# A change to a kernel

A Trainium2 kernel in raw Bass. Each change is traced through the code before it is run; then its result is given, and at the end why.

## The inputs

From the reference program:

~~~python
D_MODEL = 1024
BATCH = 1
SEQ = 512
DEPTH = 1
HEAD_DIM = 64
ROPE_THETA = 10000.0
NORM_EPS = 1e-6
NEG = -1e30
NSA_HEADS = 12
NSA_KV_GROUPS = 3
NSA_HPG = NSA_HEADS // NSA_KV_GROUPS
CMP_BLOCK = 32
CMP_STRIDE = 16
CMP_HIDDEN = 256
SLC_BLOCK = 64
SLC_TOPK = 16
WIN_SIZE = 512
SLC_Q_BLOCK = 64
WIN_Q_BLOCK = 128
DIL_PAIRS = ((128, 1), (512, 4), (2048, 16))
DIL_GROUPS = len(DIL_PAIRS)
DIL_HPG = 4
DIL_HEADS = DIL_GROUPS * DIL_HPG
DIL_NKEYS = max(w // d + 1 for w, d in DIL_PAIRS)
DIL_Q_BLOCK = 128
D_FF = 4 * D_MODEL
Q_A_COLS = NSA_HEADS * HEAD_DIM
KV_A_COLS = NSA_KV_GROUPS * HEAD_DIM
GATE_A_COLS = 3 * NSA_HEADS
QKV_B_COLS = DIL_HEADS * HEAD_DIM
IN_SIZES = (Q_A_COLS, KV_A_COLS, KV_A_COLS, KV_A_COLS, KV_A_COLS, KV_A_COLS, KV_A_COLS,
            GATE_A_COLS, QKV_B_COLS, QKV_B_COLS, QKV_B_COLS, D_MODEL, D_MODEL)
IN_COLS = sum(IN_SIZES)
SPLIT_POINTS = tuple(int(c) for c in np.cumsum(IN_SIZES)[:-1])
DEPTH_2 = 2
DIFF_HEADS = 4
SB_HEADS = 8
def setup_inputs(seed=0):
    out = dict(first_inputs(seed))
    for name, value in second_inputs(seed + 1).items():
        if name != "x":
            out[name + "_2"] = value
    return out
def setup_inputs(seed=0):
    import zlib
    import numpy as np
    out = dict(_drawn_inputs(seed))
    spreads = {}
    factors = {'norm1_g': 8.0,
     'q_norm_a': 8.0,
     'k_norm_cmp': 8.0,
     'k_norm_slc': 8.0,
     'k_norm_win': 8.0,
     'cmp_k_pos': 4.713,
     'q_norm_b': 8.0,
     'k_norm_b': 8.0,
     'norm2_g': 2.931,
     'norm_attn_2': 4.731,
     'b_gate_2': 8.0,
     'diff_lambda_2': 5.814,
     'diff_subln_2': 29.142,
     'norm_ffn_2': 4.293,
     'norm_final_2': 7.961}
    for name, (base, spread) in spreads.items():
        noise = np.random.default_rng([zlib.crc32(name.encode()), seed]).standard_normal(out[name].shape)
        drawn = base * np.exp(spread * noise) if base else spread * noise
        out[name] = __import__('jax').numpy.asarray(drawn.astype(out[name].dtype))
    for name, factor in factors.items():
        out[name] = (out[name] * factor).astype(out[name].dtype)
    return out
~~~

## The kernel

This version passes the check below. Parts that the changes do not touch are left out, as marked.

~~~python
from contextlib import ExitStack
import concourse.bass as bass
from concourse import mybir
F32 = mybir.dt.float32
F32R = mybir.dt.float32r
BF16 = mybir.dt.bfloat16
ALU = mybir.AluOpType
ACT = mybir.ActivationFunctionType
AX_X = mybir.AxisListType.X
P = 128
S = 512
D = 1024
QT = S // P
KT = D // P
HD = 64
HALF = HD // 2
EPS = 1e-6
BANK = 512
NEG = -1e30
CMP_HEADS = 4
# ... lines 21 to 24 left out
CMP_N, CMP_PAD, CMP_STRIDE, CMP_LEN = 31, 32, 16, 32
# ... lines 26 to 28 left out
RAW_RING, SPLIT_RING = 2, 3
# ... lines 30 to 34 left out
C_COS, C_SIN, C_COSC, C_SINC, C_VALID, C_ID = 0, 256, 512, 576, 640, 641
C_ALL = C_ID + P
M_ALL = N_MASK * P + QT * CMP_PAD
# ... lines 38 to 40 left out
        self.kts = max(p[5] + p[2] for p in pieces)
        self.width = max(p[6] + p[4] for p in pieces)
class Panel:
    def __init__(self, blocks, width, kts=None, rope=None, turn=False, twice=False, query=False, dest=None, tile0=0,
                 col=0, src=None, up=False, group=0, tiles=0, split_at=None):
        self.blocks, self.width, self.kts = blocks, width, kts
        self.rope, self.turn, self.twice, self.query = rope, turn, twice, query
        self.dest, self.tile0, self.col, self.src = dest, tile0, col, src
        self.up, self.group, self.tiles, self.split_at = up, group, tiles, split_at
def panel(pieces, kts=KT, row=0, **what):
# ... lines 51 to 53 left out
        at, ps = 0, []
# ... lines 55 to 59 left out
    return Panel(blocks, at, kts=kts, **what)
# ... lines 61 to 64 left out
    first = [
        ("norm", [], dict(gain="norm1")),
        ("proj", [
            panel([(w, qa, 512)], rope=G_QA, dest="qa", tile0=0, query=True),
            panel([(w, qa + 512, 256)], rope=G_QA, dest="qa", tile0=4, query=True),
            panel([(w, ks, 192)], rope=G_KS, dest="ks", tile0=0, twice=True),
# ... lines 71 to 77 left out
        ("turn", [], dict(src="y_nsa", tiles=6, tile0=0)),
# ... lines 79 to 84 left out
        ("turn", [], dict(src="y_dil", tiles=2, tile0=6)),
# ... lines 86 to 94 left out
    layer = [
        ("norm", [], dict(gain="norm_attn")),
        ("proj", [
            panel([(w, 0, 512)], rope=-1, dest="dq", tile0=0, query=True),
            panel([(w, 512, 512)], rope=-1, dest="dk", tile0=0),
            panel([(w, 1024, 512)], dest="dv", col=0)], dict(who="diff")),
        ("attend", [], dict(who="diff")),
        ("subln", [], {}),
        ("turn", [], dict(src="y_diff", tiles=4, tile0=0, gain="subln")),
# ... lines 104 to 108 left out
        ("turn", [], dict(src="y_diff", tiles=4, tile0=4)),
# ... lines 110 to 116 left out
    for kind, panels, how in first + layer:
# ... lines 118 to 120 left out
        for g, kts in enumerate(how["groups"]):
# ... lines 122 to 131 left out
def attention_units(who):
    units, sets = [], 0
    for i in range(QT):
# ... lines 135 to 147 left out
        if who == "dil":
            for h0 in range(0, DIL_HPG, 2):
                for g in range(DIL_GROUPS):
                    for hh in range(2):
                        j0 = max(0, i - 1) if g == 0 else 0
                        off, own = ((BAND, CAUSAL), (MOD4, MOD4C), (MOD16, MOD16C))[g]
                        units.append(dict(i=i, h=g * DIL_HPG + h0 + hh, br=g, set=sets, slot=g * 2 + hh, size=6, vd=HD,
                                          head0=h0, width=(i + 1 - j0) * P, j0=j0, nj=i + 1 - j0,
                                          masks=[((j - j0) * P, own if j == i else off) for j in range(j0, i + 1)]))
# ... lines 157 to 180 left out
def build(nc, A, out):
    first, layer = make_plan()
    stages = first + layer
# ... lines 184 to 189 stand in the diff
            for b in p.blocks:
                b.raw = len(blocks)
                b.spl, b.direct = n_split, n_direct
                if b.split:
                    n_split += 1
                else:
# ... lines 196 to 209 stand in the diff
            ropes = [p for p in panels if p.rope is not None]
            turns = [p for p in panels if p.rope is not None or p.turn]
            tiles = sum(turn_tiles(p) for p in turns)
            normed = [p for p in ropes if p.rope >= 0]
            a.update(staged=QT * len(panels), squares=len(normed), mean=len(normed), root=len(normed),
                     scaled=len(ropes), crossed=len(ropes), roped=len(ropes), turned_ps=tiles, turned=tiles)
# ... lines 216 to 244 left out
        spl = sum(b.split for p in panels for b in p.blocks)
        a.update(split_blocks=spl)
# ... lines 247 to 249 left out
    total, per_layer = {}, {}
    for n, st in enumerate(stages):
# ... lines 252 to 256 left out
    def value(st, name, n, loop):
        v = st[2]["base"].get(name, 0) + n
        return v if loop is None else v + loop * per_layer[name]
    with ExitStack() as ctx:
        def sb(name, shape, dt=F32, scope=ctx):
            return scope.enter_context(nc.sbuf_tensor(name, shape, dt))
        def sem(name):
            return ctx.enter_context(nc.semaphore(name))
        x_sb = sb("x_sb", [P, QT, D])
# ... lines 266 to 269 left out
        tables = sb("tables", [P, C_ALL])
        masks = sb("masks", [P, M_ALL], BF16)
        ident_b = sb("ident_b", [P, P], BF16)
        gains = sb("gains", [P, 6, HD])
        gcos, gsin = sb("gcos", [P, QT, HD]), sb("gsin", [P, QT, HD])
        small = sb("small", [P, 192])
        gcol = sb("gcol", [P, 4, KT])
        bgate = sb("bgate", [P, 2 * KT])
        sub_col = sb("sub_col", [P, 4])
# ... lines 279 to 284 left out
        ident = tables[:, C_ID:C_ID + P]
        def four(t):
            return [t[:, n, :] for n in range(4)]
        with ExitStack() as r:
            m_hi, m_lo = sb("m_hi", [P, KT, S], F32R, r), sb("m_lo", [P, KT, S], F32R, r)
        with ExitStack() as r:
# ... lines 291 to 299 stand in the diff
        with ExitStack() as r:
            sb("m_hi_six", [P, 6, S], F32, r)
            dil_pT = sb("dil_pT", [P, 2, BANK], F32, r)
# ... lines 303 to 339 left out
            stage_two = two_bufs[0]
        with ExitStack() as r:
            gate_T = sb("gate_T", [P, 16, S], F32, r)
# ... lines 343 to 358 stand in the diff
                 "acted out_ready cmp_den").split()
# ... lines 360 to 366 stand in the diff
                        stick=(None, None, stage_two))[st[2]["who"]]
        def of_blocks(n, scale, loop):
            return n * scale if loop is None else n * scale + loop * (per_layer_blocks * scale)
        def view(ring, slot, b):
            return ring[:, slot, 0:b.kts * b.width].rearrange("p (k n) -> p k n", k=b.kts)
# ... lines 372 to 383 left out
        class Splitter:
            def __init__(self, eng, which):
                self.eng, self.which, self.next = eng, which, 0
            def upto(self, st, n, loop):
                while self.next < min(n, st[2]["spl_ahead"]):
                    b = split_list[self.next]
                    slot = b.spl % SPLIT_RING
                    n_el = b.kts * b.width
                    if self.which == "hi":
                        self.eng.wait_ge(landed[b.raw % RAW_RING], landing(b, loop))
                        if b.spl >= SPLIT_RING:
                            self.eng.wait_ge(products, of_blocks(b.spl - SPLIT_RING + 1, 4, loop))
                        nc.scalar.activation(w_hi[:, slot, 0:n_el], raw[:, b.raw % RAW_RING, 0:n_el],
                                             ACT.Copy).then_inc(w_hi_ready, 1)
                    else:
                        self.eng.wait_ge(w_hi_ready, of_blocks(b.spl + 1, 1, loop))
                        nc.vector.tensor_tensor(w_lo[:, slot, 0:n_el], raw[:, b.raw % RAW_RING, 0:n_el],
                                                w_hi[:, slot, 0:n_el].bitcast(F32),
                                                ALU.subtract).then_inc(w_lo_ready, 1)
                    self.next += 1
        def last_block(p):
            return p.blocks[-1].spl
        def bank_count(p, q, loop):
            n = 4 * last_block(p) + q + 1
# ... lines 408 to 415 stand in the diff
            return (lambda t: sub_col[:, 1:2]) if st[2].get("gain") == "subln" else None
        def bufs(who):
            return dict(nsa=nsa_bufs, dil=dil_bufs, diff=two_bufs, stick=two_bufs)[who]
        def evac(eng, st, loop, units, t, pT, copy, args, name):
            u = units[t]
            eng.wait_ge(sm["probs_turned"], value(st, "probs_turned", t + 1, loop))
            if t >= 4:
                eng.wait_ge(sm["outs"], value(st, "outs", t - 3, loop))
            n = slice(0, u["nj"] * P)
# ... lines 425 to 431 stand in the diff
                    if prev is not None and prev.split:
                        sp.wait_ge(w_lo_ready, of_blocks(prev.spl + 1, 1, loop))
                    elif prev is not None:
                        sp.wait_ge(direct_used, prev.direct + 1)
                    dst = raw[:, b.raw % RAW_RING, 0:b.kts * b.width].rearrange("p (k n) -> p k n", k=b.kts)
# ... lines 437 to 442 left out
            with sp.Fori(0, LAYERS) as loop:
                loads(blocks[layer_block0:], loop)
            sp.wait_ge(stored, 16 * QT)
        @block.scalar
# ... lines 447 to 459 stand in the diff
                    nc.scalar.activation(hi[:, tile0 + t, :], ps[t % 8][:, :], ACT.Copy,
                                         scale=1.0 if gain is None else gain(t)).then_inc(sm["split_hi"], 1)
            def proj(st, loop):
# ... lines 463 to 466 left out
                def finish(p, tp):
                    for c in range(turn_tiles(p)):
                        act.wait_ge(sm["turned_ps"], value(st, "turned_ps", tp + c + 1, loop))
# ... lines 470 to 479 left out
                for k, p in enumerate(panels):
# ... lines 481 to 486 left out
                        act.wait_ge(sm["turned_ps"], value(st, "turned_ps", tp + turn_tiles(pending), loop))
                    for i in range(QT):
                        act.wait_ge(products, bank_count(p, i, loop))
                        b = ps[p.set + i]
                        if p.dest == "nsa_v":
                            nc.scalar.activation(v_nsa[:, i, :], b[:, 0:384], ACT.Copy)
                            ins = nc.scalar.activation(g_nsa[:, i, :], b[:, 384:420], ACT.Sigmoid)
# ... lines 494 to 509 left out
                    if roped:
                        n_roped += 1
                        if p.rope >= 0:
# ... lines 513 to 515 left out
                            nc.scalar.activation(small[:, 32:32 + n], small[:, 0:n], ACT.Sqrt).then_inc(sm["root"], 1)
# ... lines 517 to 520 left out
            def compress(st, loop):
# ... lines 522 to 525 left out
                for n in range(CMP_HEADS):
                    r = slice(n * CMP_PAD, (n + 1) * CMP_PAD)
                    ins = nc.scalar.activation(vc[r, :, n, :], ps[5][r, 0:192].rearrange("p (g d) -> p g d", g=3),
                                               ACT.Copy)
                ins.then_inc(sm["cmp_v"], 1)
                act.wait_ge(sm["mean"], value(st, "mean", 1, loop))
                nc.scalar.activation(small[0:96, 1:2], small[0:96, 1:2], ACT.Sqrt).then_inc(sm["root"], 1)
                act.wait_ge(sm["turned_ps"], value(st, "turned_ps", 1, loop))
                for n in range(2):
                    r = slice(n * HD, (n + 1) * HD)
                    ins = nc.scalar.activation(kc_T[r, :, n, :],
                                               ps[6][r, 0:96].rearrange("p (g c) -> p g c", g=3), ACT.Copy)
                ins.then_inc(sm["turned"], 1)
            def attend(st, loop):
                who = st[2]["who"]
# ... lines 541 to 546 stand in the diff
                    if s < len(units):
                        u = units[s]
                        W, o = u["width"], u["set"]
                        src = ps[s % 4][:, 0:W]
# ... lines 551 to 563 left out
                        else:
                            if u["slot"] == 0 and u["before"] is not None:
                                act.wait_ge(sm["combined"], value(st, "combined", u["before"] + 1, loop))
                            act.wait_ge(sm["negmax"], value(st, "negmax", s + 1, loop))
                            nc.scalar.activation(probs[:, s % 4, 0:W], src, ACT.Exp,
                                                 bias=negmax_t[:, u["place"], u["slot"]:u["slot"] + 1],
                                                 accum_out=den_t[:, u["place"], u["slot"]:u["slot"] + 1]
# ... lines 571 to 598 left out
            def add(st, loop):
                for p in st[1]:
                    spl.upto(st, last_block(p) + SPLIT_RING, loop)
            def ffn(st, loop):
                gated = st[2]["gated"]
                m = 0
                for k, p in enumerate(st[1]):
# ... lines 606 to 608 left out
                    for q in range(p.tiles + 1):
# ... lines 610 to 616 left out
                        if q >= 1:
                            t = m + q - 1
                            act.wait_ge(sm["mixed"], value(st, "mixed", t + 1, loop))
                            nc.scalar.activation(m_hi[:, p.tile0 + q - 1, :], hid_m[:, t % 2, :],
                                                 ACT.Copy).then_inc(sm["split_hi"], 1)
                    m += p.tiles
            def stage(st, loop):
                kind = st[0]
                if kind == "norm":
                    norm(st, loop)
                    turn(st, loop, h_hi, KT, 0, lambda t: gain_col(st)[:, t:t + 1])
                elif kind == "turn":
                    turn(st, loop, m_hi, st[2]["tiles"], st[2]["tile0"], turn_gain(st))
# ... lines 630 to 654 stand in the diff
        @block.gpsimd
        def _(pool):
            def proj(st, loop):
                stage_s, stage_t, stage_u = staging(st)
                n_sq = n_rope = staged = 0
                for k, p in enumerate(st[1]):
# ... lines 661 to 668 left out
                    if p.rope >= 0:
                        n_sq += 1
                        nc.gpsimd.tensor_tensor(stage_t[:, :, 0:p.width], stage_s[:, :, 0:p.width],
                                                stage_s[:, :, 0:p.width], ALU.mult).then_inc(sm["squares"], 1)
                    n_rope += 1
                    pool.wait_ge(sm["scaled"], value(st, "scaled", n_rope, loop))
# ... lines 675 to 681 left out
            def attend(st, loop):
                units, _ = attention_units("stick")
                probs = bufs("stick")[0]
                for s, u in enumerate(units):
                    W = u["width"]
# ... lines 687 to 689 left out
            def mix(st, loop):
                for t in range(8):
                    pool.wait_ge(sm["parts"], value(st, "parts", t + 1, loop))
                    nc.gpsimd.tensor_tensor(part_a[:, t % 2, :], part_a[:, t % 2, :], part_b[:, t % 2, :],
                                            ALU.add).then_inc(sm["mixed"], 1)
                    pool.wait_ge(sm["split_hi"], value(st, "split_hi", t + 1, loop))
                    nc.gpsimd.tensor_tensor(h_lo[:, t, :], part_a[:, t % 2, :], h_hi[:, t, :].bitcast(F32),
                                            ALU.subtract).then_inc(sm["split_lo"], 1)
            def ffn(st, loop):
                t = 0
                for p in st[1]:
                    if not p.up:
                        continue
                    for q in range(p.tiles):
                        pool.wait_ge(sm["split_hi"], value(st, "split_hi", t + 1, loop))
                        nc.gpsimd.tensor_tensor(m_lo[:, p.tile0 + q, :], hid_m[:, t % 2, :],
                                                m_hi[:, p.tile0 + q, :].bitcast(F32),
                                                ALU.subtract).then_inc(sm["split_lo"], 1)
                        t += 1
            def stage(st, loop):
                f = dict(proj=proj, attend=attend, mix=mix, ffn=ffn).get(st[0])
                if f and not (st[0] == "attend" and st[2]["who"] != "stick") and not (st[0] == "proj" and st[2]["who"] == "stick"):
                    f(st, loop)
                    pool.drain().then_inc(stage_end, 1)
# ... lines 714 to 739 stand in the diff
                               A["lam_inits"][bass.ds(loop, 1)].to_broadcast([P, 2])).then_inc(col_in, 16)
                pool.dma_start(lam_in[:, :],
                               A["diff_lambda_2"][bass.ds(loop, 1)].rearrange("a r d -> a (r d)").to_broadcast(
# ... lines 743 to 749 stand in the diff
            def turn(st, loop, hi, lo, tiles, tile0, gain):
                for t in range(tiles):
                    dve.wait_ge(sm["split_hi"], value(st, "split_hi", t + 1, loop))
                    nc.vector.scalar_tensor_tensor(lo[:, tile0 + t, :], ps[t % 8][:, :],
                                                   1.0 if gain is None else gain(t),
# ... lines 755 to 773 stand in the diff
                for k, p in enumerate(st[1]):
                    spl.upto(st, last_block(p) + SPLIT_RING, loop)
                    staged += QT
                    if p.rope is None:
                        if p.turn:
# ... lines 779 to 817 left out
                        dve.sem_inc(sm["scaled"], 1)
# ... lines 819 to 823 left out
                        dve.wait_ge(sm["turned_ps"], value(st, "turned_ps", tiles, loop))
# ... lines 825 to 880 left out
            def combine(st, loop, who, u, half):
# ... lines 882 to 954 left out
                nc.vector.tensor_tensor(y, y, parts[:, 256:384], ALU.add)
            def attend(st, loop):
                who = st[2]["who"]
                units, sets = attention_units(who)
                pT = bufs(who)[1]
# ... lines 960 to 965 stand in the diff
                    dve.drain()
                    nc.vector.tensor_reduce(small[:, 0:2], prod, AX_X, ALU.add).then_inc(sm["lam_dots"], 1)
                    dve.wait_ge(sm["lam_exps"], value(st, "lam_exps", 1, loop))
                    nc.vector.tensor_tensor(sub_col[:, 3:4], small[:, 3:4], small[:, 2:3], ALU.subtract)
# ... lines 970 to 1032 left out
            def mix(st, loop):
                for k, p in enumerate(st[1]):
                    spl.upto(st, last_block(p) + SPLIT_RING, loop)
                    dve.wait_ge(products, bank_count(p, 3, loop))
                    for q in range(2):
                        t = 2 * k + q
                        if t >= 2:
                            dve.wait_ge(sm["split_lo"], value(st, "split_lo", t - 1, loop))
                        nc.vector.tensor_tensor(part_a[:, t % 2, :], ps[bank_set(k) + q][:, :], gate_T[:, t, :],
                                                ALU.mult)
                        nc.vector.tensor_tensor(part_b[:, t % 2, :], ps[bank_set(k) + 2 + q][:, :],
                                                gate_T[:, 8 + t, :], ALU.mult).then_inc(sm["parts"], 1)
            def add_panel(st, k, p, loop):
                for i in range(QT):
                    dve.wait_ge(products, bank_count(p, i, loop))
                    xs = x_sb[:, i, p.col:p.col + BANK]
                    nc.vector.tensor_tensor(xs, xs, ps[bank_set(k) + i][:, :], ALU.add).then_inc(sm["added"], 1)
            def add(st, loop):
                for k, p in enumerate(st[1]):
                    spl.upto(st, last_block(p) + SPLIT_RING, loop)
                    add_panel(st, k, p, loop)
            def ffn(st, loop):
                gated = st[2]["gated"]
                m = 0
# ... lines 1057 to 1064 stand in the diff
                        dve.wait_ge(products, bank_count(p, 3, loop))
                    for q in range(p.tiles):
                        t = m + q
                        if t >= 2:
                            dve.wait_ge(sm["split_lo"], value(st, "split_lo", t - 1, loop))
# ... lines 1070 to 1080 left out
            def stage(st, loop):
                kind = st[0]
                if kind == "norm":
                    norm(st, loop)
                    turn(st, loop, h_hi, h_lo, KT, 0, lambda t: gain_col(st)[:, t:t + 1])
                elif kind == "turn":
                    turn(st, loop, m_hi, m_lo, st[2]["tiles"], st[2]["tile0"], turn_gain(st))
# ... lines 1088 to 1116 stand in the diff
            def turn(st, loop, src, tiles):
                for t in range(tiles):
# ... lines 1119 to 1128 stand in the diff
                for q in range(outs):
                    for k in range(b.kts):
                        kt = k_at + k
# ... lines 1132 to 1136 left out
                        else:
                            o = ps[base + q][:, :]
                            ops = ((hi[:, k, n], x_hi[:, kt, :]), (hi[:, k, n], x_lo[:, kt, :]),
                                   (lo[:, k, n], x_hi[:, kt, :]))
                        for e, (l, r) in enumerate(ops):
# ... lines 1142 to 1150 stand in the diff
            def proj(st, loop):
                stage_s, stage_t, stage_u = staging(st)
                tiles, staged, ropes, pending = 0, 0, 0, None
                released = {}
                def turn_panel(p):
# ... lines 1156 to 1160 left out
                    for c in range(turn_tiles(p)):
                        if c >= 4:
                            pe.wait_ge(sm["turned"], value(st, "turned", tiles - 3, loop))
                        for i in range(QT):
                            src = stage_u[:, i, c * P:(c + 1) * P]
                            ins = nc.tensor.transpose(ps[p.set + c % 4][:, i * P:(i + 1) * P], src, ident)
                        ins.then_inc(sm["turned_ps"], 1)
# ... lines 1168 to 1309 left out
            def mix(st, loop):
                for k, p in enumerate(st[1]):
# ... lines 1312 to 1314 left out
                    for b in p.blocks:
# ... lines 1316 to 1318 left out
                        parts = [(0, 0, cut), (2, cut, KT)]
                        parts = [(o, max(a, k_at), min(e, k_at + b.kts), a, e) for o, a, e in parts]
                        parts = [x for x in parts if x[1] < x[2]]
                        for o, ka, kb, a, e in parts:
                            for q in range(2):
                                n = slice(q * P, (q + 1) * P)
                                for kt in range(ka, kb):
# ... lines 1326 to 1328 left out
                                    for m, (l, r) in enumerate(ops):
                                        ins = nc.tensor.matmul(ps[base + o + q][:, :], l, r,
                                                               start=(kt == a and m == 0),
                                                               stop=(kt == e - 1 and m == 2))
                                ins.then_inc(products, 4 // (2 * len(parts)))
                        k_at += b.kts
            def add(st, loop):
                for k, p in enumerate(st[1]):
                    gemm(st, p, bank_set(k), h_hi, h_lo, True, loop)
            def ffn(st, loop):
                done = {"up": 0, "down": 0}
                readers = []
                for k, p in enumerate(st[1]):
                    if k >= 2:
                        pe.wait_ge(sm[readers[k - 2][0]], value(st, *readers[k - 2], loop))
                    if p.up:
                        done["up"] += p.tiles
# ... lines 1346 to 1359 stand in the diff
                    dict(proj=proj, compress=compress, attend=attend, gates=gates, mix=mix, add=add,
                         ffn=ffn)[kind](st, loop)
                if kind == "subln":
# ... lines 1363 to 1371 stand in the diff
                for st in layer:
                    stage(st, loop)
def shape_tables():
# ... lines 1375 to 1381 left out
    tables = np.zeros((P, C_ALL), np.float32)
# ... lines 1383 to 1387 left out
    tables[0:96, C_COSC:C_COSC + HD] = np.tile(c, (3, 1))
    tables[0:96, C_SINC:C_SINC + HD] = np.tile(s, (3, 1))
# ... lines 1390 to 1397 left out
    masks = np.concatenate([np.where(m, 0.0, NEG) for m in seen], 1).astype(np.float32)
# ... lines 1399 to 1401 left out
    return dict(tables=tables, masks=masks, lam_inits=lam)
# ... lines 1403 to 1417 left out
~~~

## The check

Each version is built for the chip and then run in the instruction-level simulator with its race detector on. The run must end, and the outputs must be finite and agree with the reference within bounds. A version can fail by a data race, a semaphore race, a deadlock, NaN or inf, wrong values, a read of memory that it has not written, or a refusal by the build. The simulator fills memory that was never written with NaN and refuses most reads of bytes that still belong to an earlier tile. The race detector takes semaphore waits and drains, with what follows from them, as order. Queue order serves between TensorE's matmuls and transposes, except in the row-tile case below; on another engine it does not order a compute instruction's write after an earlier compute instruction's read, whatever the distance. It also counts as data races, when nothing orders them, two engines on one PSUM bank and 32-partition quadrant, reads included; two matmuls from different row tiles of one tiling mode into one bank and quadrant; and two Pool instructions in which different Q7 cores both read or both write the same 16 partitions, the cores being counted from each operand's start partition. A wait on an engine's compute instruction covers its earlier compute instructions. Most reads of SBUF or PSUM bytes last written under another tensor's name are refused, padding included.

## Change 1, to the kernel above

~~~diff
--- before.py
+++ after.py
@@ -184,6 +184,7 @@
     blocks, n_split, n_direct = [], 0, 0
     layer_block0 = None
     for n, (kind, panels, how) in enumerate(stages):
+        how["follows"] = stages[n - 1][0] if n else None
         if n == len(first):
             layer_block0 = len(blocks)
         for p in panels:
@@ -196,14 +197,15 @@
                     n_direct += 1
                 blocks.append(b)
         last = n == len(first) - 1 or n == len(stages) - 1 or stages[n + 1][0] == "compress"
-        how["spl_ahead"] = n_split + (0 if last else SPLIT_RING)
+        before_norm = not last and stages[n + 1][0] == "norm"
+        how["spl_ahead"] = n_split + (0 if last else SPLIT_RING - 1 if before_norm else SPLIT_RING)
     per_layer_blocks = len(blocks) - layer_block0
     assert per_layer_blocks % (RAW_RING * SPLIT_RING) == 0 and len(first) > 0
     def adds(stage):
         kind, panels, how = stage
         a = dict(stage_end=4)
         if kind == "norm":
-            a.update(squares=QT, mean=1, root=1, scaled=QT, turned_ps=KT, split_hi=KT, split_lo=KT)
+            a.update(squares=QT, mean=QT, root=QT, scaled=QT, turned_ps=KT, split_hi=KT, split_lo=KT)
         if kind == "turn":
             a.update(turned_ps=how["tiles"], split_hi=how["tiles"], split_lo=how["tiles"])
         if kind == "proj":
@@ -291,9 +293,6 @@
             stage_s, stage_t = sb("stage_s", [P, QT, BANK], F32, r), sb("stage_t", [P, QT, BANK], F32, r)
             stage_u = sb("stage_u", [P, QT, BANK], F32, r)
         with ExitStack() as r:
-            h_nat = sb("h_nat", [P, QT, D], F32, r)
-            square_junk = sb("square_junk", [P, D], F32, r)
-        with ExitStack() as r:
             nsa_bufs = (sb("nsa_probs", [P, 4, BANK], F32, r), four(sb("nsa_pT", [P, 4, BANK], F32, r)),
                         sb("nsa_parts", [P, 512], F32, r))
             cmp_x = sb("cmp_x", [P, NSA_GROUPS, P], F32, r)
@@ -343,16 +342,17 @@
             part_a, part_b = sb("part_a", [P, 2, S], F32, r), sb("part_b", [P, 2, S], F32, r)
         with ExitStack() as r:
             act_out, hid_m = sb("act_out", [P, 2, S], F32, r), sb("hid_m", [P, 2, S], F32, r)
+            square_junk, root_diag = sb("square_junk", [P, D], F32, r), sb("root_diag", [P, QT, P], F32, r)
             g_final, out_sb = sb("g_final", [P, D], F32, r), sb("out_sb", [P, QT, D], F32, r)
         with ExitStack() as r:
             mask_f = sb("mask_f", [P, M_ALL], F32, r)
         ps = [ctx.enter_context(nc.psum_tensor(f"bank{b}", [P, BANK], F32)) for b in range(8)]
-        x_in, consts_in, col_in = sem("x_in"), sem("consts_in"), sem("col_in")
+        x_in = [sem(f"x_in{i}") for i in range(QT)]
+        consts_in, more_in, gain_in, col_in = sem("consts_in"), sem("more_in"), sem("gain_in"), sem("col_in")
         landed = [sem(f"landed{i}") for i in range(RAW_RING)]
         w_hi_ready, w_lo_ready, products, direct_used = (sem("w_hi_ready"), sem("w_lo_ready"), sem("products"),
                                                          sem("direct_used"))
         stage_end = sem("stage_end")
-        setup = sem("setup")
         names = ("squares mean root scaled turned_ps turned split_hi split_lo staged crossed roped hidden_ps hidden "
                  "gate_arg gate_sig cmp_ps cmp_v cmp_bias scores probs probs_turned pT_act pT_dve outs combined "
                  "stick_scan stick_weights negmax lse_gap lse_exp lam_dots lam_exps gated parts mixed added "
@@ -360,7 +360,7 @@
         sm = {n: sem(n) for n in names}
         sm["stage_end"] = stage_end
         sm["direct_used"] = direct_used
-        stored = sem("stored")
+        stored, final_in = sem("stored"), sem("final_in")
         block = ctx.enter_context(nc.Block())
         def staging(st):
             return dict(nsa=(stage_s, stage_t, stage_u), dil=stage_dil, diff=(stage_s, stage_t, stage_u),
@@ -408,8 +408,7 @@
             return n if loop is None else n + loop * (4 * per_layer_blocks)
         def bank_set(k):
             return 4 * (k % 2)
-        CONST_LOADS = 14
-        LAYER_LOADS = 6
+        CONST_LOADS, MORE_LOADS, LAYER_LOADS = 2, 12, 5
         def gain_col(st):
             return gcol[:, dict(norm1=0, norm2=1, norm_attn=2, norm_ffn=3)[st[2]["gain"]], :]
         def turn_gain(st):
@@ -425,7 +424,8 @@
             copy(pT[t % 4][:, n], ps[4 + t % 2][:, n], *args).then_inc(sm[name], 1)
         @block.sync
         def _(sp):
-            sp.dma_start(x_sb[:, :, :], A["x"][0].rearrange("(i p) n -> p i n", p=P)).then_inc(x_in, 16)
+            for i in range(QT):
+                sp.dma_start(x_sb[:, i, :], A["x"][0, i * P:(i + 1) * P, :]).then_inc(x_in[i], 16)
             def loads(bs, loop):
                 for b in bs:
                     prev = blocks[b.raw - RAW_RING] if b.raw >= RAW_RING else None
@@ -447,13 +447,25 @@
         def _(act):
             spl = Splitter(act, "hi")
             def norm(st, loop):
-                for i in range(QT):
+                for i in range(QT + 1):
+                    if i < QT:
+                        if st is first[0]:
+                            act.wait_ge(x_in[i], 16)
+                        else:
+                            act.wait_ge(sm["added"], value(st, "added", i + 1 - QT, loop))
+                        if i:
+                            act.wait_ge(sm["squares"], value(st, "squares", i, loop))
+                        nc.scalar.activation(square_junk[:, :], x_sb[:, i, :], ACT.Square,
+                                             accum_out=small[:, i:i + 1]).then_inc(sm["squares"], 1)
                     if i:
-                        act.wait_ge(sm["squares"], value(st, "squares", i, loop))
-                    nc.scalar.activation(square_junk[:, :], x_sb[:, i, :], ACT.Square,
-                                         accum_out=small[:, i:i + 1]).then_inc(sm["squares"], 1)
-                act.wait_ge(sm["mean"], value(st, "mean", 1, loop))
-                nc.scalar.activation(small[:, 4:8], small[:, 4:8], ACT.Sqrt).then_inc(sm["root"], 1)
+                        act.wait_ge(sm["mean"], value(st, "mean", i, loop))
+                        nc.scalar.activation(small[:, 3 + i:4 + i], small[:, 3 + i:4 + i],
+                                             ACT.Sqrt).then_inc(sm["root"], 1)
+                spl.upto(st, st[2]["spl_ahead"], loop)
+                if st is first[0]:
+                    act.wait_ge(consts_in, CONST_LOADS * 16)
+                if st is layer[0]:
+                    act.wait_ge(gain_in, loop * 16 + 16)
             def turn(st, loop, hi, tiles, tile0, gain):
                 for t in range(tiles):
                     act.wait_ge(sm["turned_ps"], value(st, "turned_ps", t + 1, loop))
@@ -541,6 +553,7 @@
                 units, sets = attention_units(who)
                 probs, pT, parts = bufs(who)
                 if who == "diff":
+                    act.wait_ge(col_in, loop * (16 * LAYER_LOADS) + 16 * LAYER_LOADS)
                     act.wait_ge(sm["lam_dots"], value(st, "lam_dots", 1, loop))
                     nc.scalar.activation(small[:, 2:4], small[:, 0:2], ACT.Exp).then_inc(sm["lam_exps"], 1)
                 for s in range(len(units) + LAG_OUT):
@@ -630,25 +643,28 @@
                 else:
                     dict(proj=proj, compress=compress, attend=attend, subln=subln, gates=gates, mix=mix, add=add,
                          ffn=ffn)[kind](st, loop)
+                act.drain().then_inc(stage_end, 1)
                 spl.upto(st, st[2]["spl_ahead"], loop)
-                act.drain().then_inc(stage_end, 1)
-                act.wait_ge(sm["stage_end"], value(st, "stage_end", 4, loop))
-            act.wait_ge(x_in, 16)
-            act.wait_ge(consts_in, CONST_LOADS * 16)
-            act.wait_ge(setup, 1)
+                if kind not in ("add", "ffn"):
+                    act.wait_ge(sm["stage_end"], value(st, "stage_end", 4, loop))
+            act.dma_start(tables[:, :], A["tables"]).then_inc(consts_in, 16)
+            act.dma_start(gcol[:, 0, :], A["norm1_g"][0].rearrange("(k p) -> p k", p=P),
+                          allow_slow_non_contiguous=True).then_inc(consts_in, 16)
             for st in first:
                 stage(st, None)
             with act.Fori(0, LAYERS) as loop:
-                act.wait_ge(col_in, loop * (16 * LAYER_LOADS) + 16 * LAYER_LOADS)
                 for st in layer:
                     stage(st, loop)
-            for i in range(QT):
+            for i in range(QT + 1):
+                if i < QT:
+                    act.wait_ge(sm["added"], total["added"] + per_layer["added"] + i + 1 - QT)
+                    if i:
+                        act.wait_ge(sm["squares"], total["squares"] + per_layer["squares"] + i)
+                    nc.scalar.activation(square_junk[:, :], x_sb[:, i, :], ACT.Square,
+                                         accum_out=small[:, i:i + 1]).then_inc(sm["squares"], 1)
                 if i:
-                    act.wait_ge(sm["squares"], total["squares"] + per_layer["squares"] + i)
-                nc.scalar.activation(square_junk[:, :], x_sb[:, i, :], ACT.Square,
-                                     accum_out=small[:, i:i + 1]).then_inc(sm["squares"], 1)
-            act.wait_ge(sm["mean"], total["mean"] + per_layer["mean"] + 1)
-            nc.scalar.activation(small[:, 4:8], small[:, 4:8], ACT.Sqrt).then_inc(sm["root"], 1)
+                    act.wait_ge(sm["mean"], total["mean"] + per_layer["mean"] + i)
+                    nc.scalar.activation(small[:, 3 + i:4 + i], small[:, 3 + i:4 + i], ACT.Sqrt).then_inc(sm["root"], 1)
             for i in range(QT):
                 act.wait_ge(sm["out_ready"], i + 1)
                 act.dma_start(out[0, i * P:(i + 1) * P, :], out_sb[:, i, :]).then_inc(stored, 16)
@@ -714,26 +730,25 @@
                 else:
                     pool.sem_inc(stage_end, 1)
                 pool.wait_ge(sm["stage_end"], value(st, "stage_end", 4, loop))
-            pool.dma_start(tables[:, :], A["tables"]).then_inc(consts_in, 16)
-            pool.dma_start(mask_f[:, :], A["masks"]).then_inc(consts_in, 16)
+            pool.dma_start(mask_f[:, :], A["masks"]).then_inc(more_in, 16)
             for n, g in enumerate(("q_norm_a", "k_norm_cmp", "k_norm_slc", "k_norm_win", "q_norm_b", "k_norm_b")):
-                pool.dma_start(gains[:, n, :], A[g].to_broadcast([P, HD])).then_inc(consts_in, 16)
-            for n, g in enumerate(("norm1_g", "norm2_g")):
-                pool.dma_start(gcol[:, n, :], A[g][0].rearrange("(k p) -> p k", p=P),
-                               allow_slow_non_contiguous=True).then_inc(consts_in, 16)
+                pool.dma_start(gains[:, n, :], A[g].to_broadcast([P, HD])).then_inc(more_in, 16)
+            pool.dma_start(gcol[:, 1, :], A["norm2_g"][0].rearrange("(k p) -> p k", p=P),
+                           allow_slow_non_contiguous=True).then_inc(more_in, 16)
             for n, g in enumerate(("cmp_k_pos", "cmp_v_pos")):
                 pool.dma_start(pos_col[:, n, :],
                                A[g][0].rearrange("(k l) d -> (l d) k", l=2),
-                               allow_slow_non_contiguous=True).then_inc(consts_in, 16)
+                               allow_slow_non_contiguous=True).then_inc(more_in, 16)
             for n, g in enumerate(("cmp_k_w2", "cmp_v_w2")):
                 pool.dma_start(w2_sb[:, n, :, :],
-                               A[g][0].rearrange("(k p) n -> p k n", p=P)).then_inc(consts_in, 16)
-            pool.wait_ge(consts_in, CONST_LOADS * 16)
+                               A[g][0].rearrange("(k p) n -> p k n", p=P)).then_inc(more_in, 16)
             for st in first:
                 stage(st, None)
             with pool.Fori(0, LAYERS) as loop:
-                for dst, src in ((gcol[:, 2, :], "norm_attn_2"), (gcol[:, 3, :], "norm_ffn_2"),
-                                 (bgate[:, :], "b_gate_2"), (sub_col[:, 0:1], "diff_subln_2")):
+                pool.dma_start(gcol[:, 2, :], A["norm_attn_2"][bass.ds(loop, 1)].rearrange("a (k p) -> p (a k)", p=P),
+                               allow_slow_non_contiguous=True).then_inc(gain_in, 16)
+                for dst, src in ((gcol[:, 3, :], "norm_ffn_2"), (bgate[:, :], "b_gate_2"),
+                                 (sub_col[:, 0:1], "diff_subln_2")):
                     pool.dma_start(dst, A[src][bass.ds(loop, 1)].rearrange("a (k p) -> p (a k)", p=P),
                                    allow_slow_non_contiguous=True).then_inc(col_in, 16)
                 pool.dma_start(lam_init[:, :],
@@ -743,7 +758,7 @@
                                    [P, 4 * HD])).then_inc(col_in, 16)
                 for st in layer:
                     stage(st, loop)
-            pool.dma_start(g_final[:, :], A["norm_final_2"].unsqueeze(0).to_broadcast([P, D])).then_inc(consts_in, 16)
+            pool.dma_start(g_final[:, :], A["norm_final_2"].unsqueeze(0).to_broadcast([P, D])).then_inc(final_in, 16)
         @block.vector
         def _(dve):
             spl = Splitter(dve, "lo")
@@ -755,19 +770,27 @@
                                                    hi[:, tile0 + t, :].bitcast(F32), ALU.mult,
                                                    ALU.subtract).then_inc(sm["split_lo"], 1)
             def norm(st, loop):
-                dve.wait_ge(sm["squares"], value(st, "squares", QT, loop))
-                nc.vector.tensor_scalar(small[:, 4:8], small[:, 0:4], 1.0 / D, EPS, ALU.mult,
-                                        ALU.add).then_inc(sm["mean"], 1)
-                dve.wait_ge(sm["root"], value(st, "root", 1, loop))
-                nc.vector.reciprocal(small[:, 0:4], small[:, 4:8])
-                dve.drain()
                 for i in range(QT):
-                    nc.vector.tensor_scalar(h_nat[:, i, :], x_sb[:, i, :], small[:, i:i + 1], None,
-                                            ALU.mult).then_inc(sm["scaled"], 1)
+                    a, b, c = (small[:, o + i:o + i + 1] for o in (0, 4, 8))
+                    dve.wait_ge(sm["squares"], value(st, "squares", i + 1, loop))
+                    nc.vector.tensor_scalar(b, a, 1.0 / D, EPS, ALU.mult, ALU.add).then_inc(sm["mean"], 1)
+                    dve.wait_ge(sm["root"], value(st, "root", i + 1, loop))
+                    nc.vector.reciprocal(c, b)
+                    if st is first[0] and i == 0:
+                        dve.wait_ge(consts_in, CONST_LOADS * 16)
+                    dve.drain()
+                    nc.vector.tensor_scalar(root_diag[:, i, :], ident, c, None, ALU.mult).then_inc(sm["scaled"], 1)
+                spl.upto(st, st[2]["spl_ahead"], loop)
+                if st is layer[0]:
+                    dve.wait_ge(gain_in, loop * 16 + 16)
             def proj(st, loop):
                 stage_s, stage_t, stage_u = staging(st)
                 n_root, n_rope, staged, tiles, now, prev = 0, 0, 0, 0, None, None
                 if st is first[1]:
+                    dve.wait_ge(more_in, MORE_LOADS * 16)
+                    nc.vector.tensor_copy(ident_b[:, :], ident)
+                    nc.vector.tensor_copy(masks[:, :], mask_f[:, :])
+                    dve.drain()
                     nc.vector.memset(cmp_in[:, :, S - 1:S + 16], 0.0)
                     nc.vector.memset(kc_T[:, :, :, :], 0.0)
                     nc.vector.memset(vc[:, :, :, :], 0.0)
@@ -960,6 +983,7 @@
                 for s, u in enumerate(units):
                     u["at"] = s
                 if who == "diff":
+                    dve.wait_ge(col_in, loop * (16 * LAYER_LOADS) + 16 * LAYER_LOADS)
                     lam = lam_in[:, :].rearrange("p (a b d) -> p a b d", a=2, b=2)
                     prod = bufs(who)[2][:, 0:2 * HD].rearrange("p (a d) -> p a d", a=2)
                     nc.vector.tensor_tensor(prod, lam[:, :, 0, :], lam[:, :, 1, :], ALU.mult)
@@ -1057,8 +1081,6 @@
                 for k, p in enumerate(st[1]):
                     spl.upto(st, last_block(p) + SPLIT_RING, loop)
                     if not p.up:
-                        if k and not st[1][k - 1].up and st[1][k - 1].group != p.group:
-                            pass
                         add_panel(st, k, p, loop)
                         continue
                     if gated:
@@ -1088,29 +1110,24 @@
                 else:
                     dict(proj=proj, compress=compress, attend=attend, subln=subln, gates=gates, mix=mix, add=add,
                          ffn=ffn)[kind](st, loop)
+                dve.drain().then_inc(stage_end, 1)
                 spl.upto(st, st[2]["spl_ahead"], loop)
-                dve.drain().then_inc(stage_end, 1)
                 dve.wait_ge(sm["stage_end"], value(st, "stage_end", 4, loop))
-            dve.wait_ge(x_in, 16)
-            dve.wait_ge(consts_in, CONST_LOADS * 16)
-            nc.vector.tensor_copy(ident_b[:, :], ident)
-            nc.vector.tensor_copy(masks[:, :], mask_f[:, :])
-            dve.drain().then_inc(setup, 1)
             for st in first:
                 stage(st, None)
             with dve.Fori(0, LAYERS) as loop:
-                dve.wait_ge(col_in, loop * (16 * LAYER_LOADS) + 16 * LAYER_LOADS)
                 for st in layer:
                     stage(st, loop)
-            dve.wait_ge(sm["squares"], total["squares"] + per_layer["squares"] + QT)
-            nc.vector.tensor_scalar(small[:, 4:8], small[:, 0:4], 1.0 / D, EPS, ALU.mult,
-                                    ALU.add).then_inc(sm["mean"], 1)
-            dve.wait_ge(sm["root"], total["root"] + per_layer["root"] + 1)
-            nc.vector.reciprocal(small[:, 0:4], small[:, 4:8])
-            dve.drain()
-            dve.wait_ge(consts_in, CONST_LOADS * 16 + 16)
             for i in range(QT):
-                nc.vector.scalar_tensor_tensor(out_sb[:, i, :], x_sb[:, i, :], small[:, i:i + 1], g_final[:, :],
+                a, b, c = (small[:, o + i:o + i + 1] for o in (0, 4, 8))
+                dve.wait_ge(sm["squares"], total["squares"] + per_layer["squares"] + i + 1)
+                nc.vector.tensor_scalar(b, a, 1.0 / D, EPS, ALU.mult, ALU.add).then_inc(sm["mean"], 1)
+                dve.wait_ge(sm["root"], total["root"] + per_layer["root"] + i + 1)
+                nc.vector.reciprocal(c, b)
+                if i == 0:
+                    dve.wait_ge(final_in, 16)
+                dve.drain()
+                nc.vector.scalar_tensor_tensor(out_sb[:, i, :], x_sb[:, i, :], c, g_final[:, :],
                                                ALU.mult, ALU.mult).then_inc(sm["out_ready"], 1)
         @block.tensor
         def _(pe):
@@ -1119,10 +1136,16 @@
                     if t >= 8:
                         pe.wait_ge(sm["split_lo"], value(st, "split_lo", t - 7, loop))
                     for i in range(QT):
-                        if st[0] == "norm" and t == 0:
-                            pe.wait_ge(sm["scaled"], value(st, "scaled", i + 1, loop))
                         ins = nc.tensor.transpose(ps[t % 8][:, i * P:(i + 1) * P], src[:, i, t * P:(t + 1) * P], ident)
                     ins.then_inc(sm["turned_ps"], 1)
+            def turn_normed(st, loop):
+                for i in range(QT):
+                    pe.wait_ge(sm["scaled"], value(st, "scaled", i + 1, loop))
+                    for t in range(KT):
+                        ins = nc.tensor.matmul(ps[t][:, i * P:(i + 1) * P], x_sb[:, i, t * P:(t + 1) * P],
+                                               root_diag[:, i, :], start=True, stop=True)
+                        if i == QT - 1:
+                            ins.then_inc(sm["turned_ps"], 1)
             def multiply(p, b, k_at, base, x_hi, x_lo, natural, loop, outs=4, width=None, begin=None, end=None, inc=1):
                 slot = b.spl % SPLIT_RING
                 hi, lo = view(w_hi, slot, b), view(w_lo, slot, b)
@@ -1142,9 +1165,15 @@
                             ins = nc.tensor.matmul(o, l, r, start=(kt == 0 and e == 0),
                                                    stop=(kt == p.kts - 1 and e == 2))
                     ins.then_inc(products, 1)
-            def gemm(st, p, base, x_hi, x_lo, natural, loop, before=None):
+            def gemm(st, p, base, x_hi, x_lo, natural, loop):
                 k_at = 0
                 for b in p.blocks:
+                    if p is st[1][0] and st[2]["follows"] in ("norm", "mix"):
+                        pe.wait_ge(sm["split_lo"], value(st, "split_lo", k_at + b.kts - KT, loop))
+                        if st[2]["follows"] == "mix":
+                            pe.wait_ge(sm["parts"], value(st, "parts", -2, loop))
+                    if st[0] == "ffn" and not p.up:
+                        pe.wait_ge(sm["split_lo"], value(st, "split_lo", p.tiles_before + k_at + b.kts, loop))
                     pe.wait_ge(w_lo_ready, of_blocks(b.spl + 1, 1, loop))
                     multiply(p, b, k_at, base, x_hi, x_lo, natural, loop)
                     k_at += b.kts
@@ -1346,14 +1375,14 @@
                         readers.append(("mixed", done["up"]))
                         gemm(st, p, bank_set(k), h_hi, h_lo, False, loop)
                     else:
-                        pe.wait_ge(sm["split_lo"], value(st, "split_lo", done["up"], loop))
+                        p.tiles_before = done["up"] - p.kts
                         done["down"] += QT
                         readers.append(("added", done["down"]))
                         gemm(st, p, bank_set(k), m_hi, m_lo, True, loop)
             def stage(st, loop):
                 kind = st[0]
                 if kind == "norm":
-                    turn(st, loop, h_nat, KT)
+                    turn_normed(st, loop)
                 elif kind == "turn":
                     turn(st, loop, dict(y_nsa=y_nsa, y_dil=y_dil, y_diff=y_two)[st[2]["src"]], st[2]["tiles"])
                 elif kind != "subln":
@@ -1363,9 +1392,8 @@
                     pe.sem_inc(stage_end, 1)
                 else:
                     pe.drain().then_inc(stage_end, 1)
-                pe.wait_ge(sm["stage_end"], value(st, "stage_end", 4, loop))
-            pe.wait_ge(consts_in, CONST_LOADS * 16)
-            pe.wait_ge(setup, 1)
+                if kind not in ("norm", "mix"):
+                    pe.wait_ge(sm["stage_end"], value(st, "stage_end", 4, loop))
             for st in first:
                 stage(st, None)
             with pe.Fori(0, LAYERS) as loop:
~~~

### Trace

1. The hunks, in order.
 - Plan: `how["follows"]` is added, and `spl_ahead` becomes `SPLIT_RING - 1` before a norm. Norm `mean` and `root` become QT.
 - Buffers: `h_nat` goes. `square_junk` and a new `root_diag` join the `act_out` scope.
 - Semaphores: `x_in` becomes four, `setup` goes, and `more_in`, `gain_in`, `final_in` arrive. Constant loads split 2 + 12, layer loads 1 + 5.
 - Sync: x is loaded in four DMAs.
 - Scalar: norm runs per token tile. The `stage_end` increment moves before `spl.upto`. Its wait is skipped after add and ffn.
 - Pool: the tables load moves to Scalar, and the constants wait goes.
 - Vector: norm builds diagonals. The copies of `ident` and `mask_f` move into `first[1]`.
 - Tensor: `turn_normed` uses matmuls. `gemm` gets fine waits. The stage wait is skipped after norm and mix.

2. Norm arithmetic. `matmul(ps[t][:, i*P:(i+1)*P], x_sb tile, root_diag[:, i, :])` gives x_tile.T @ diag(c), the transposed scaled tile. Each of 8 banks gets four start=True matmuls on disjoint columns 0, 128, 256, 384. A start clears the bank's bits but not its data, as the Trainium skill's PSUM page states, and nothing accumulates, so the values stay. `turned_ps` rises 8 times at i = 3, matching KT.

3. Small columns: sums in 0..3, means in 4..7, reciprocals in 8..11. Scalar roots `small[:, 3+i:4+i]` for i = 1..4, i.e. columns 4..7, after `mean` i. Vector takes the reciprocal after `root` i+1, then drains before using c. `square_junk` is rewritten only after the preceding `squares`. For i = 0 the last norm's write is behind earlier stage waits. Closed.

4. Can Scalar's skipped wait confuse `stage_end`? After add it waits `added`, then `mean`, which Vector posts only after the full add-stage count. Scalar's norm increment therefore comes after all four old ones. The final tile counts use `i + 1 - QT`: -3, -2, -1, 0 from the base, which follows the last panel's four increments. Closed.

5. Tensor after mix. The add stage's first block waits `split_lo` and `parts` at base - 2, so 6 of 8 parts. Mix panels 0..2 are then read, and panel 2 used banks 0..3, which add panel 0 writes. Panel 1 uses banks 4..7 after the full `split_lo`, which implies all 8 parts. This holds.

6. Tensor after norm. With a first block of 4 K tiles, the wait is base - 8 + 4. Tiles 0..3 are split and banks 0..3 are read out, the banks of panel 0. A block of fewer than 4 tiles would leave bank 3 unread; the block sizes are in left-out lines. At 4 tiles it closes.

7. Constants. Scalar and Vector each wait `consts_in` at 32 before `gcol[:, 0, :]`, and Vector also before `ident`. Tensor gets `ident` through `scaled` and later stage waits. Each pass raises `gain_in` by 16 and `col_in` by 80, and the waits match. The pool overwrites these only after the prior stage's full count.

8. Who else owns `mask_f`'s bytes? It is the only tensor of its scope: `with ExitStack() as r: mask_f = sb("mask_f", [P, M_ALL], F32, r)`. Leaving a scope frees its space, so every such scope starts at one base. `m_hi_six`, which reserves six `m_hi` tiles before `dil_pT`, confirms that overlay. The scope beginning with `stage_s` therefore starts at the same byte. `stage_s` covers 4 * 512 * 4 = 8192 bytes per partition. `mask_f` contains at least the six named masks plus 128 columns, 896 * 4 = 3584 bytes, so it lies on `stage_s`.

9. Is `mask_f` safe during norm? `square_junk` starts after `act_out` and `hid_m`, at 8192 bytes. The exact `N_MASK` is left out; up to 15 masks fit below that. No printed norm write meets it.

10. Is `mask_f` safe in `first[1]`? Before, Scalar and Tensor waited `setup`, which followed `tensor_copy(masks, mask_f)` and a drain. Now Vector, after norm, passes its stage wait, then `wait_ge(more_in, 192)`, then copies `ident` and `mask_f`. Scalar passes the same norm-stage wait, which covers only Vector's norm drain. It then enters proj, waits `products` for panel 0 and evacuates. The destination store is in left-out lines, but `staged` precedes the pool's reads of `stage_s`, and the first panel is a rope panel.

11. Could `products` depend on Vector's copy? Panel 0 is 512 wide; at 4 K tiles per block it has blocks 0 and 1. Vector's norm already ran `spl.upto(st, spl_ahead)` with `spl_ahead` = 0 + 3, so blocks 0..2 have `w_lo_ready` before the norm drain. Tensor skips the norm stage wait and needs only `split_lo` and `w_lo_ready`. Panel 0 completes without anything Vector does in proj. A single block of 8 gives the same result. A division making four blocks would need Vector's proj split, yet it would meet the bank problem of step 6.

12. Thus Scalar's write of `stage_s` and Vector's read of `mask_f` have no semaphore chain between them, nor is the `mask_f` DMA ordered before the Scalar write: Scalar waits `consts_in`, never `more_in`. The pool queue does not help, since its own norm stage is a `sem_inc` that does not await its DMAs. Timing may put the copy first, but no wait orders the pair.

13. `root_diag` against later `act_out` scope use, and `g_final` under `final_in`: the final Vector code waits 16 before reading. The load follows the pool's last stage wait. Closed.

14. Forecast: the unordered pair on the shared base bytes, `mask_f` read by Vector against `stage_s` written by Scalar, is the first fault met, as a data race. If the constants landed very late, the same bytes would give a data race too, Scalar's write against the `mask_f` DMA. The remaining doubt is a wait inside Scalar's left-out proj lines.

Verdict before the run: it fails with a data race (chance of passing: 22 in 100).

### Result

The version passed the check.

## Why change 1 passed

A near version failed with a semaphore race:

~~~text
SemaphoreRace: Activation (I-871) waits for semaphore $100 x_in >= 16, which can be met by SP (I-52) (incremented it to 16) and also by SP (I-55) (incremented it to 64): on hardware the wait may pass after either.
~~~

From that version to this one (the hunks that bear on the fault; 4 others are left out):

~~~diff
--- before.py
+++ after.py
@@ -347,6 +348,6 @@
             mask_f = sb("mask_f", [P, M_ALL], F32, r)
         ps = [ctx.enter_context(nc.psum_tensor(f"bank{b}", [P, BANK], F32)) for b in range(8)]
-        x_in, consts_in, more_in, gain_in, col_in = (sem("x_in"), sem("consts_in"), sem("more_in"), sem("gain_in"),
-                                                     sem("col_in"))
+        x_in = [sem(f"x_in{i}") for i in range(QT)]
+        consts_in, more_in, gain_in, col_in = sem("consts_in"), sem("more_in"), sem("gain_in"), sem("col_in")
         landed = [sem(f"landed{i}") for i in range(RAW_RING)]
         w_hi_ready, w_lo_ready, products, direct_used = (sem("w_hi_ready"), sem("w_lo_ready"), sem("products"),
@@ -425,5 +426,5 @@
         def _(sp):
             for i in range(QT):
-                sp.dma_start(x_sb[:, i, :], A["x"][0, i * P:(i + 1) * P, :]).then_inc(x_in, 16)
+                sp.dma_start(x_sb[:, i, :], A["x"][0, i * P:(i + 1) * P, :]).then_inc(x_in[i], 16)
             def loads(bs, loop):
                 for b in bs:
@@ -450,5 +451,5 @@
                     if i < QT:
                         if st is first[0]:
-                            act.wait_ge(x_in, 16 * (i + 1))
+                            act.wait_ge(x_in[i], 16)
                         else:
                             act.wait_ge(sm["added"], value(st, "added", i + 1 - QT, loop))
~~~

The riskiest place is the split x load. Scalar now starts on tile 0 while the other three loads may be in flight. Each load raises its own semaphore, `then_inc(x_in[i], 16)`, and Scalar waits `act.wait_ge(x_in[i], 16)` before squaring `x_sb[:, i, :]`. Only one increment can meet each wait.

The near version put all four loads on one `x_in` and waited `16 * (i + 1)`. The message names a wait for 16 that SP's I-52 (to 16) or I-55 (to 64) can meet. The Trainium skill's DMA page gives the hardware reason: engines finish independently, so a shared count can fill with parts of several loads.

Other readers inherit the order. Vector's `squares` wait follows Scalar's x wait, and Tensor waits `scaled` before reading each tile.

The late `mask_f` copy also holds. In `ffn`, `hid_m` is read while `m_lo` and `m_hi` are live, so the scope of `act_out` and `hid_m` must lie outside them. `m_hi` and `m_lo` take 32768 bytes per partition; the three stage tensors take 24576. The `mask_f` scope opens after that later scope closes, so it likely shares that later base, away from `stage_s`. The statement that moves the base is not printed, so this placement is inferred from lifetimes.

The trace in hindsight. Step 8 went wrong: "Leaving a scope frees its space, so every such scope starts at one base." The overlay of `m_hi_six` was taken as proof for every scope. The printed Pool `ffn` refutes it: it subtracts `m_hi[:, p.tile0 + q, :]` from `hid_m[:, t % 2, :]` and writes `m_lo`. If `hid_m` began in the space of `m_hi`, the working kernel would overwrite its own operand.

Steps 10 to 12 correctly found no printed wait between the mask copy and Scalar's staging writes, but that matters only if the bytes overlap. The fallback in step 14, a data race with the `mask_f` DMA, rests on the same false placement. Step 9's 8192-byte offset of `square_junk` within its scope still stands; the length of `mask_f` is not printed.

No step tested `x_in`. Step 1 listed it, and step 7 checked only the constant and layer loads. The per-tile lines `then_inc(x_in[i], 16)` and `act.wait_ge(x_in[i], 16)` were the check to make.

To carry over. When one DMA is split so that compute can start on its first part, check that every part waited for alone has its own semaphore, or that each increment its wait does not count is ordered after that wait or after the increments it counts. Before calling two scoped tensors aliases, test the assumed base against tensors the passing code holds live together.
